# A change to a kernel

A Trainium2 kernel in raw Bass. Each change is traced through the code before it is run; then its result is given, and at the end why.

## The inputs

From the reference program:

~~~python
D_MODEL = 1024
BATCH = 1
SEQ = 512
DEPTH = 2
HEAD_DIM = 64
ROPE_THETA = 500000.0
ROT_DIMS = HEAD_DIM // 4
NORM_EPS = 1e-6
D_FF = 2816
Q_BLOCK = 128
MASK_BIG = 1e30
NSA_HEADS = 8
NSA_KV_GROUPS = 2
NSA_HPG = NSA_HEADS // NSA_KV_GROUPS
CMP_LEN = 32
CMP_STRIDE = 16
CMP_HIDDEN = 2 * HEAD_DIM
SEL_LEN = 64
SEL_TOPN = 16
SEL_LOCAL = 2
WIN_LEN = 512
DIL_HEADS = 8
DIL_PAIRS = ((128, 1), (512, 4), (2048, 16))
MLA_HEADS = 16
MLA_Q_RANK = 256
MLA_KV_RANK = 128
MLA_NOPE = 64
MLA_ROPE = 32
MLA_V = 64
NSA_Q_W = NSA_HEADS * HEAD_DIM
NSA_KV_W = NSA_KV_GROUPS * HEAD_DIM
NSA_GATE_W = 3 * NSA_HEADS
DIL_W = DIL_HEADS * HEAD_DIM
EVEN_IN_SPLITS = (NSA_Q_W,) + (NSA_KV_W,) * 6 + (NSA_GATE_W,) + (DIL_W,) * 3
EVEN_IN_W = sum(EVEN_IN_SPLITS)
EVEN_OUT_W = NSA_Q_W + DIL_W
MLA_IN_W = MLA_Q_RANK + MLA_KV_RANK + MLA_ROPE
N_EVEN = (DEPTH + 1) // 2
N_ODD = DEPTH // 2
CTX_LEN = 256
GRID_W = 64
N_MIXERS = 3
MIXER_POOL = 0
MIXER_ATTN = 1
MIXER_RET = 2
ATTN_HEADS = 8
def setup_inputs(seed=0):
    out = dict(first_inputs(seed))
    for name, value in second_inputs(seed + 1).items():
        if name != "x":
            out[name + "_2"] = value
    return out
def setup_inputs(seed=0):
    import zlib
    import numpy as np
    out = dict(_drawn_inputs(seed))
    spreads = {}
    factors = {'ffn1_norm': 4.299,
     'ffn2_norm': 4.75,
     'mix_norm': 6.912,
     'nsa_cmp_pos_k': 8.0,
     'nsa_cmp_pos_v': 2.686,
     'mla_q_norm': 8.0,
     'mla_kv_norm': 8.0,
     'final_norm': 2.759,
     'ctx_2': 5.181,
     'ada_b_2': 3.743,
     'pool_b_2': 8.0,
     'pool_scale_2': 3.966,
     'attn_q_gain_2': 8.0,
     'attn_k_gain_2': 8.0,
     'ffn_conv_b_2': 32.722}
    for name, (base, spread) in spreads.items():
        noise = np.random.default_rng([zlib.crc32(name.encode()), seed]).standard_normal(out[name].shape)
        drawn = base * np.exp(spread * noise) if base else spread * noise
        out[name] = jnp.asarray(drawn.astype(out[name].dtype))
    for name, factor in factors.items():
        out[name] = (out[name] * factor).astype(out[name].dtype)
    return out
~~~

## The kernel

This version passes the check below. Parts that the changes do not touch are left out, as marked.

~~~python
from contextlib import ExitStack
import concourse.bass as bass
from concourse import mybir
import numpy as np
F32 = mybir.dt.float32
F32R = mybir.dt.float32r
ALU = mybir.AluOpType
ACT = mybir.ActivationFunctionType
AX = mybir.AxisListType
P = 128
D_MODEL = 1024
KT = D_MODEL // P
# ... lines 13 to 16 left out
HD = 64
# ... lines 18 to 21 left out
CHUNK = 1024
EPS = 1e-6
CMP_LEN, CMP_STRIDE = 32, 16
N_CMP = SEQ // CMP_STRIDE - CMP_LEN // CMP_STRIDE + 1
# ... lines 26 to 39 left out
def rotation(rows, cos, sin, heads):
    cos[:], sin[:] = 1.0, 0.0
    for first, half, ang in heads:
# ... lines 43 to 45 left out
        for d in range(half):
            rows[first + half + d, first + d] = -1.0
            rows[first + d, first + half + d] = 1.0
# ... lines 49 to 79 left out
VECTOR_GROUPS = []
# ... lines 81 to 97 left out
        self.sem, self.planned = sem, 0
    def plan(self, n):
        first = self.planned
        self.planned += n
        return first
class Phase:
    def __init__(self, kind, first=0, n=0, half=0, norm=None, stream=None, mod=None, layer=None, wg=None, wu=None, wd=None,
                 xT=None, x_sig=None, T=None, xin=0, units=0, full=False, per_t=0, tab_in=0, work=None, mask=None, dim=0, heads=None,
                 later=(), ada=None):
        self.kind = kind
        self.first, self.n, self.half, self.norm, self.stream, self.mod, self.layer, self.wg = first, n, half, norm, stream, mod, layer, wg
        self.wu, self.wd, self.xT, self.x_sig, self.T, self.xin, self.units, self.full = wu, wd, xT, x_sig, T, xin, units, full
        self.per_t, self.tab_in, self.work, self.mask, self.dim, self.heads, self.later = per_t, tab_in, work, mask, dim, heads, later
        self.ada, self.before = ada, None
        self.side, self.pool, self.pool_out, self.ready, self.next = None, None, None, False, None
INPUTS = ("x", "ffn1_norm", "ffn1_w_gate", "ffn1_w_up", "ffn1_w_down", "ffn2_norm", "ffn2_w_gate", "ffn2_w_up",
          "ffn2_w_down", "mix_norm", "ev_w_in", "ev_w_out", "nsa_cmp_pos_k", "nsa_cmp_pos_v", "nsa_cmp_k_w1",
          "nsa_cmp_k_w2", "nsa_cmp_v_w1", "nsa_cmp_v_w2", "mla_w_in", "mla_q_norm", "mla_kv_norm", "mla_w_uq",
          "mla_w_ukv", "mla_w_out", "final_norm", "c_2", "ctx_2", "c_ctx_2", "ada_w_2", "ada_b_2", "norm_w_2",
          "pool_w_2", "pool_b_2", "pool_scale_2", "attn_w_qkv_2", "attn_q_gain_2", "attn_k_gain_2", "attn_w_o_2",
          "ffn_w_up_2", "ffn_conv_w_2", "ffn_conv_b_2", "ffn_w_down_2")
def build(nc, w, tables, out):
    ctx = ExitStack()
    with ctx:
# ... lines 122 to 136 left out
        w_raw = sb("w_raw", [P, SLOTS, CHUNK], F32)
        w_hi = sb("w_hi", [P, SLOTS, CHUNK], F32R)
        w_lo = sb("w_lo", [P, SLOTS, CHUNK], F32R)
# ... lines 140 to 149 left out
        ada = sb("ada", [P, 2, 2, 48], F32)
# ... lines 151 to 158 left out
        cond = sb("cond", [P, 2, KT], F32)
# ... lines 160 to 173 left out
        ada_raw = arena("ada_raw", [P, 3, CHUNK], F32, 53248)
        ada_acc = arena("ada_acc", [P, 2, 3 * CHUNK], F32, 65536)
        ada_turned = arena("ada_turned", [P, CHUNK], F32, 53248)
# ... lines 177 to 260 left out
        ada_full = [sem(f"ada_full{i}") for i in range(3)]
        ada_used = sem("ada_used")
# ... lines 263 to 265 left out
        x_done = sem("x_done")
# ... lines 267 to 282 left out
        trc_s = sem("trc_s")
# ... lines 284 to 344 left out
        phases = []
        bank_half = [0]
        def phase(kind, widths, **what):
            ph = Phase(kind, first=len(chunks), n=len(widths), half=bank_half[0], **what)
            ph.before = phases[-1] if phases else None
            chunks.extend(widths)
            phases.append(ph)
# ... lines 352 to 361 left out
        def x_state(stream):
            return {"x": (x_T, x_done, SEQ), "ctx": (ctx_T, c_done, CTX)}[stream]
        def norm_plan(ph, adds=KT - 1):
# ... lines 365 to 369 left out
        def side_plan(mod=None):
            side = Phase("side", mod=mod, xin=c_done.planned)
# ... lines 372 to 376 left out
        def pool_plan(tiles, v, sig, xT, T):
# ... lines 378 to 381 left out
            st.xin, st.pt0 = sig.planned, pt_s.plan(KT)
            sig.plan(KT)
            return st
        def ffn_phase(kind, wg, wu, wd, stream="x", side=None, pooled_sums=False, **what):
            ph = phase(kind, [CHUNK] * (3 * FT + (2 if kind == "conv_ctx" else 0)), wg=wg, wu=wu, wd=wd, stream=stream, **what)
            ph.xT, ph.x_sig, ph.T = x_state(stream)
            ph.xin = ph.x_sig.planned
            ph.hid = hid_ctx if kind == "conv_ctx" else hid
            if side is not None:
                ph.side = side_plan(*side)
            if kind != "conv_ctx":
                norm_plan(ph, KT if pooled_sums else KT - 1)
            ph.g0, ph.u0, ph.silu0 = gate_s.plan(FT), up_s.plan(FT), silu_s.plan(FT)
            ph.h0, ph.hh0, ph.hl0 = h_s.plan(FT), h_hi_s.plan(FT), h_lo_s.plan(FT)
            if ph.ada is not None:
                ph.used0, ph.full0 = ada_used.plan(27), ada_full[0].plan(16 * 8)
                ph.turn0, ph.part0 = ada_turn.plan(3 * ph.ada[2]), ada_parts.plan(3 * ph.ada[2])
                ph.sum0_ada, ph.trc0 = ada_sum.plan(1), trc_s.plan(1)
            ph.d0 = down_s.plan(KT - 1)
            ph.x_sig.plan(KT)
            if kind in ("conv_ffn", "conv_ctx"):
                ph.cv0, ph.cx0 = conv_s.plan(2 * FT), cx_s.plan(2 * FT)
            bank_half[0] ^= 4
# ... lines 405 to 408 left out
        x_done.plan(KT)
# ... lines 410 to 413 left out
        trc_s.plan(len(VECTOR_GROUPS))
# ... lines 415 to 423 left out
        def out_plan(ph, hi, lo):
# ... lines 425 to 428 left out
            x_done.plan(KT)
            bank_half[0] ^= 4
        def even_phase():
            ph = phase("even", [CHUNK] * 8 + [560] * 4 + [CHUNK] * 12 + [CHUNK] * 8, norm=("mix_norm", 0))
            ph.xT, ph.x_sig, ph.T, ph.xin = x_T, x_done, SEQ, x_done.planned
# ... lines 434 to 444 left out
            def pair(f, rows):
                return F_hi(f)[rows, :], F_r[rows, f, :]
            def head(f_q, f_k, side, v, out, need, gate=None):
                rows = slice(HD * side, HD * side + HD)
                return dict(q=pair(f_q, rows), k=pair(f_k, rows), v=v, out=out, gate=gate, need=ph.qk0 + need)
# ... lines 450 to 470 left out
        def mla_phase():
            ph = phase("mla", [832] * 4 + [768] * 4 + [CHUNK] * 2 + [CHUNK] * 8, norm=("mix_norm", 8))
            ph.xT, ph.x_sig, ph.T, ph.xin = x_T, x_done, SEQ, x_done.planned
# ... lines 474 to 485 left out
        def pool_phase():
            ph = phase("pool", [CHUNK] * 2)
            ph.xin = x_done.planned
# ... lines 489 to 491 left out
        for l in range(2):
            ffn_phase("ffn", w["ffn1_w_gate"][l], w["ffn1_w_up"][l], w["ffn1_w_down"][l],
                      norm=("ffn1_norm", 8 * l), ada=(l, 0, 2), side=((), None)[l])
# ... lines 495 to 498 left out
            ffn_phase("ffn", w["ffn2_w_gate"][l], w["ffn2_w_up"][l], w["ffn2_w_down"][l],
                      norm=("ffn2_norm", 8 * l), ada=(l, 3, 2 - l), side=(None, ((0, 1, 1),))[l])
        phases[-1].pool_out = pooled
        def v_at(first, it, step):
            return first if it is None else it * step + first
        def attn_phase():
            ph = phase("attn", [CHUNK] * 16 + [CHUNK] * 8)
            ph.x_sig, ph.xin = x_done, x_done.planned
            ph.ctx = conv_x.side
            ph.ctx.T = CTX
            ph.lat = Phase("lat", xT=x_T, x_sig=x_done, T=SEQ, xin=x_done.planned, mod=(1, 0, 0), half=ph.half)
# ... lines 510 to 533 left out
        prior = phases[-1]
        conv_c = conv_phase(0, "ctx", 1, "conv_ctx")
        conv_c.input = prior.side
        conv_c.xdone0 = x_done.planned
        xs = Phase("x_pool", xin=x_done.planned)
        xs.sq0, xs.sum0, xs.ss0, xs.root0, xs.rstd0 = sq_s.plan(2 * KT), sum_s.plan(2 * KT), ss_s.plan(2), root_s.plan(2), rstd_s.plan(2)
        x_done.plan(KT)
        conv_c.xs = xs
        conv_c.pool = pool_plan(tiles_x, 0, x_done, x_T, SEQ)
        conv_c.mm0 = pool_mm_s.plan(6)
        conv_x = conv_phase(0, "x", 0, side=((1, 0, 1),), pooled_sums=True)
        conv_x.ready = True
        conv_x.ss_bank = conv_x.half
        conv_x.nrm0, conv_x.aff0 = nrm_s.plan(KT), aff_s.plan(KT)
        conv_c.after = conv_x
# ... lines 549 to 551 left out
        ph = phase("store", [])
        ph.xin = x_done.planned
        ph.tv0, ph.vt0 = tv_s.plan(8), vt_s.plan(8)
# ... lines 555 to 583 left out
        def unit_step(k):
            return 7 + 3 * k // 2
        def ctx_down(b, k):
            return b + 2 * FT + 1 + k + (k >= 2)
        for i, ph in enumerate(phases):
            following = [x for x in phases[i + 1:] if x.kind != "pool"][:1]
            ph.next = following[0] if following and following[0].kind in ("ffn", "even", "mla") else None
        phases[-1].next = None
        block = ctx.enter_context(nc.Block())
        @block.sync
        def _(sp):
            def load(dst, src, what):
                sp.dma_start(dst, src).then_inc(what.sem, 16)
                what.plan(16)
            def load_rows(name, ap):
                g, row, n = VECTORS[name]
                load(vec_rows[row:row + n, g, :], ap, load_v if g == 0 else load_c)
            def chunk(n, src, it=None, step=0, shape=None):
                s = n % SLOTS
                if it is not None or n >= SLOTS:
                    sp.wait_ge(lo_made.sem, v_at(n - SLOTS + 1, it, step))
# ... lines 605 to 608 left out
                sp.dma_start(dst, src).then_inc(raw_full[s].sem, 16)
# ... lines 610 to 640 left out
            for ph in phases:
# ... lines 642 to 653 left out
                elif ph.kind in ("ffn", "conv_ffn"):
                    wg = ph.wg.rearrange("(k p) f -> p k f", p=P)
                    wu = ph.wu.rearrange("(k p) f -> p k f", p=P)
                    def gate_up(f, it=None):
                        at = bass.ds(v_at(f * P, it, 2 * P), P)
                        chunk(b + 2 * f, wg[:, :, at], it, 4)
                        chunk(b + 2 * f + 1, wu[:, :, at], it, 4)
                    def ada_load(u, i):
                        l, g0, _ = ph.ada
                        sp.wait_ge(ada_used.sem, v_at(ph.used0 + u + 1 - 3, i, 3))
                        rows = w["ada_w_2"][l].rearrange("(k p) f -> p k f", p=P)[:, bass.ds(v_at(-1, i, 1), 1), :]
                        at = (g0 + u) * CHUNK
                        sp.dma_start(ada_raw[:, u, :].unsqueeze(1), rows[:, :, at:at + CHUNK]).then_inc(ada_full[u].sem, 16)
                    for f in range(2):
                        gate_up(f)
                    if ph is phases[0]:
                        late_loads()
                    with sp.Fori(1, 9) as i:
                        gate_up(0, i)
                        if ph.ada is not None:
                            ada_load(0, i)
                        gate_up(1, i)
                        if ph.ada is not None:
                            ada_load(1, i)
                            ada_load(2, i)
                    with sp.Fori(9, FT // 2) as i:
                        gate_up(0, i)
                        gate_up(1, i)
                    first = b + 2 * FT
                    with sp.Fori(0, (FT - 2) // 4) as i:
                        for u in range(4):
                            chunk(first + u, ph.wd[bass.ds(i * (4 * P) + u * P, P), :], i, 4)
                    for k in (FT - 2, FT - 1):
                        chunk(first + k, ph.wd[k * P:(k + 1) * P, :])
                elif ph.kind == "even":
                    win = w["ev_w_in"][0].rearrange("(k p) f -> p k f", p=P)
                    for c in range(24):
# ... lines 691 to 693 left out
                        if c == 3:
                            sp.wait_ge(x_done.sem, ph.xin)
                            for dst, name, rows in ((rope[:, 0, :], "rope_cos", P), (rope[:, 1, :], "rope_sin", P),
# ... lines 697 to 702 left out
                                sp.dma_start(dst, tables[0:rows, a:a + width]).then_inc(tab_s.sem, 16)
                    for k in range(4):
                        chunk(b + 24 + k, w["ev_w_out"][0][k * P:(k + 1) * P, :])
                    sp.wait_ge(w_used.sem, b + 24)
                    for kv, name in enumerate(("nsa_cmp_k_w1", "nsa_cmp_v_w1")):
                        src = w[name][0].rearrange("(l d) h -> d l h", d=HD)
                        for g in range(2):
                            sp.dma_start(w1[HD * g:HD * g + HD, kv, :, :], src).then_inc(w1_s.sem, 16)
                    sp.dma_start(w2[:, 0, :], w["nsa_cmp_k_w2"][0]).then_inc(w1_s.sem, 16)
                    sp.dma_start(w2[:, 1, :], w["nsa_cmp_v_w2"][0]).then_inc(w1_s.sem, 16)
                    for k in range(4, KT):
                        chunk(b + 24 + k, w["ev_w_out"][0][k * P:(k + 1) * P, :])
                elif ph.kind == "mla":
# ... lines 716 to 718 left out
                    sp.wait_ge(x_done.sem, ph.xin)
                    for dst, name in ((rope_mla[:, 0, :], "mla_cos"), (rope_mla[:, 1, :], "mla_sin"),
                                      (swap_mla[:, :], "mla_swap"), (mask_mla[:, :], "causal")):
                        a, width = TABLES[name]
                        sp.dma_start(dst, tables[:, a:a + width]).then_inc(tab_s.sem, 16)
# ... lines 724 to 726 left out
                    for c in range(2):
                        chunk(b + 8 + c, w["mla_w_ukv"][0][:, c * CHUNK:(c + 1) * CHUNK])
                    for k in range(KT):
                        chunk(b + 10 + k, w["mla_w_out"][0][k * P:(k + 1) * P, :])
                elif ph.kind == "pool":
                    for c in range(2):
                        chunk(b + c, pool_w[:, 4 * c:4 * c + 4, :])
                elif ph.kind == "attn":
                    src = w["attn_w_qkv_2"][0].rearrange("(k p) f -> p k f", p=P)
                    for c in range(16):
# ... lines 737 to 739 left out
                        if c == 3:
                            sp.wait_ge(x_done.sem, ph.xin)
                            for dst, name in ((grid[:, 0, :], "grid_cos"), (grid[:, 1, :], "grid_sin"),
                                              (swap_att[:, :], "grid_swap"), (zeros[:, :], "zeros")):
                                a, width = TABLES[name]
                                sp.dma_start(dst, tables[:, a:a + width]).then_inc(tab_s.sem, 16)
                    for k in range(KT):
                        chunk(b + 16 + k, w["attn_w_o_2"][0][k * P:(k + 1) * P, :])
                elif ph.kind == "store":
                    dst = out[0].rearrange("(c p) f -> p c f", p=P)
                    for k in range(0, KT, 2):
                        sp.wait_ge(vt_s.sem, ph.vt0 + k + 2)
                        sp.dma_start(dst[:, :, k * P:(k + 2) * P], x_out[:, :, k * P:(k + 2) * P]).then_inc(out_s.sem, 16)
                    sp.wait_ge(out_s.sem, 16 * 4)
        @block.tensor
        def _(pe):
# ... lines 756 to 760 left out
            def w_ready(n, it=None, step=0):
                pe.wait_ge(lo_made.sem, v_at(n + 1, it, step))
            def rows_to_columns(g, bank):
                rows = VECTOR_GROUPS[g]
                nc.tensor.transpose(ps[:, bank, 0:rows], vec_rows[0:rows, g, :], ident[0:rows, 0:rows]).then_inc(tr_s.sem, 1)
# ... lines 766 to 769 left out
            for k in range(KT):
                if k % 4 == 0:
                    pe.wait_ge((load_x, load_y)[k // 4].sem, (load_x, load_y)[k // 4].planned)
                if k >= 4:
                    pe.wait_ge(x_done.sem, k - 3)
# ... lines 775 to 777 left out
            def late_turns():
                pe.wait_ge(load_c.sem, load_c.planned)
                for g in range(1, len(VECTOR_GROUPS)):
                    if g == 4:
                        pe.wait_ge(trc_s.sem, 2)
                    rows_to_columns(g, 5 + (g - 1) % 3)
                for k in range(KT):
                    turn = k + 4
                    if turn - 3 < 4:
                        pe.wait_ge(trc_s.sem, turn - 1)
# ... lines 788 to 888 left out
            def fold_ada(prev, bank, taken=True):
                pe.wait_ge(ada_parts.sem, prev.part0 + 3 * prev.ada[2])
# ... lines 891 to 896 left out
                if taken:
                    pe.wait_ge(trc_s.sem, prev.trc0 + 1)
# ... lines 899 to 913 left out
            for ph in phases:
                b = ph.first
                if ph.kind == "even":
                    half = ph.half
                    for g in range(6):
# ... lines 919 to 922 left out
                        for j in range(4):
# ... lines 924 to 926 left out
                            for kk in range(2):
# ... lines 928 to 930 left out
                                for t in range(3 if g == 2 else 4):
                                    if (g, k) == (0, 0):
                                        pe.wait_ge(x_done.sem, ph.xin - KT + t + 1)
# ... lines 934 to 1012 left out
                elif ph.kind == "mla":
                    half = ph.half
                    for j in range(4):
                        n = b + j
                        w_ready(n)
                        for kk in range(2):
                            k = 2 * j + kk
                            pe.wait_ge(a_lo_s.sem, ph.al0 + k + 1)
                            for t in range(4):
                                at, width = ((0, P), (P, P), (2 * P, P), (320, 96))[t]
                                if k == 0:
                                    pe.wait_ge(x_done.sem, ph.xin - KT + t + 1)
# ... lines 1025 to 1096 left out
                elif ph.kind == "pool":
                    for m in range(KT):
                        if m % 2 == 0:
                            pe.wait_ge(x_done.sem, ph.xin - KT + 5 + m // 2)
# ... lines 1101 to 1105 left out
                elif ph.kind == "attn":
# ... lines 1107 to 1157 left out
                    pe.wait_ge(x_done.sem, ph.xin - KT + 4)
                    for g in range(4):
                        T = CTX if g == 0 else SEQ
                        ready, ready0 = (c_lo_s, ph.ctx.lo0) if g == 0 else (a_lo_s, ph.lat.al0)
# ... lines 1162 to 1167 left out
                        for j in range(4):
                            n = b + 4 * g + j
                            w_ready(n)
                            for kk in range(2):
                                k = 2 * j + kk
                                pe.wait_ge(ready.sem, ready0 + k + 1)
# ... lines 1174 to 1187 left out
                elif ph.kind == "store":
                    for k in range(KT):
                        pe.wait_ge(x_done.sem, ph.xin - KT + k + 1)
                        if k == 0:
                            pe.wait_ge(x_done.sem, ph.xin)
# ... lines 1193 to 1197 left out
                if ph.kind in ("ffn", "conv_ffn", "conv_ctx"):
# ... lines 1199 to 1202 left out
                    def gate_up(f, it=None, peeled=False):
                        for side in range(2):
                            n = b + 2 * f + side
                            w_ready(n, it, 4)
                            s = n % SLOTS
                            bank = ps[:, half + 2 * (f % 2) + side, 0:T]
                            if side == 0 and f >= 2:
                                pe.wait_ge(free.sem, v_at(free0 + per * (f - 1), it, 2 * per))
                            for k in range(KT):
                                if peeled and side == 0:
                                    if ph.kind == "conv_ctx":
                                        pe.wait_ge(c_lo_s.sem, ph.input.lo0 + k + 1)
                                    else:
                                        pe.wait_ge(a_lo_s.sem, ph.al0 + k + 1)
                                last = three(bank, w_hi[:, s, k * P:(k + 1) * P], w_lo[:, s, k * P:(k + 1) * P],
                                             a_hi[:, k, 0:T], a_lo[:, k, 0:T], k == 0, k == KT - 1)
                            last.then_inc(w_used.sem, 1)
                    if ph.kind == "conv_ctx":
                        pe.wait_ge(x_done.sem, ph.xdone0 - KT + 2)
                        gate_up(0, peeled=True)
                        pe.wait_ge(x_done.sem, ph.xdone0 - KT + 4)
                        for f in range(1, FT):
                            gate_up(f)
                            if f == 2:
                                pe.wait_ge(x_done.sem, ph.xdone0)
# ... lines 1228 to 1259 left out
                        pe.wait_ge(trc_s.sem, ph.before.trc0 + 1)
# ... lines 1261 to 1273 left out
                    if ph.kind == "ffn":
                        if ph.pool_out is not None:
                            pe.wait_ge(pt_s.sem, ph.pool_out.pool.pt0 + 2)
# ... lines 1277 to 1294 left out
                    def down(k, it=None, first=False):
                        n = b + 2 * FT + k
                        w_ready(n, it, 4)
                        pe.wait_ge(h_lo_s.sem, v_at(ph.hl0 + k + 1, it, 4))
# ... lines 1299 to 1329 left out
        def split_hi(act, n, it=None, step=0):
# ... lines 1331 to 1333 left out
            act.wait_ge(raw_full[s].sem, v_at(16 * (n // SLOTS + 1), it, 16 * step // SLOTS))
            if it is not None or n >= SLOTS:
                act.wait_ge(w_used.sem, v_at(n - SLOTS + 1, it, step))
# ... lines 1337 to 1342 left out
        def split_lo(dve, n, it=None, step=0):
# ... lines 1344 to 1346 left out
            dve.wait_ge(hi_made.sem, v_at(n + 1, it, step))
# ... lines 1348 to 1356 left out
        def _(act):
            do = nc.scalar.activation
            def gained_input(ph):
                T, x = ph.T, ph.xT
                name, i0 = ph.norm
                for k in range(KT):
                    act.wait_ge(ph.x_sig.sem, ph.xin - KT + k + 1)
# ... lines 1364 to 1366 left out
            def square(ph, k, first=None):
                act.wait_ge(ph.x_sig.sem, ph.xin - KT + k + 1 if first is None else max(first, ph.xin - KT + k + 1))
# ... lines 1369 to 1381 left out
            def side_square(side, k):
                act.wait_ge(c_done.sem, side.xin - KT + k + 1)
# ... lines 1384 to 1396 left out
            def pool_affine(st, k, unit, gain):
# ... lines 1398 to 1401 left out
                do(st.tiles.into[:, k % 2, PAD:PAD + st.T], unit, ACT.Identity, scale=gain,
                   bias=ada[:, l, v, k:k + 1]).then_inc(pi_s.sem, 1)
# ... lines 1404 to 1406 left out
            def pool_result(st, m, t, src):
                v = st.mod[2]
                if m >= 2:
                    act.wait_ge(st.x_sig.sem, st.xin + m - 1)
# ... lines 1411 to 1460 left out
            act.wait_ge(trc_s.sem, 1)
            split_hi(act, 0)
            split_hi(act, 1)
            for ph in phases:
# ... lines 1465 to 1617 left out
                elif ph.kind in ("ffn", "conv_ffn", "conv_ctx"):
# ... lines 1619 to 1646 left out
                    def gated(f, it=None):
                        if ph.kind != "ffn":
                            for side, t in enumerate((t1, t2)):
                                if side == 0 and (f or it is not None):
                                    act.wait_ge(h_s.sem, v_at(ph.h0 + f, it, 2))
                                act.wait_ge(w_used.sem, v_at(b + 2 * f + side + 1, it, 4))
                                do(t[:, 0:T], ps[:, ph.half + 2 * (f % 2) + side, 0:T], ACT.Identity,
                                   scale=conv_column(1, side, f, it), bias=conv_column(3, side, f, it)).then_inc(conv_s.sem, 1)
                                if side == 0:
                                    act.wait_ge(cx_s.sem, v_at(ph.cx0 + 2 * f + 1, it, 4))
                                    do(t1[:, 0:T], t1[:, 0:T], ACT.Silu).then_inc(silu_s.sem, 1)
                        else:
                            act.wait_ge(gate_s.sem, v_at(ph.g0 + f + 1, it, 2))
                            do(t1[:, 0:T], t1[:, 0:T], ACT.Silu).then_inc(silu_s.sem, 1)
                    def hidden_hi(k, it=None):
                        act.wait_ge(h_s.sem, v_at(ph.h0 + k + 1, it, 4))
                        if k or it is not None:
                            act.wait_ge(w_used.sem, v_at(b + 2 * FT + k - 1, it, 4))
# ... lines 1665 to 1667 left out
                    def step(f, it=None):
                        split_hi(act, b + 2 * f + 2, it, 4)
                        split_hi(act, b + 2 * f + 3, it, 4)
                        if f == FT - 1:
                            hidden_hi(0)
                        gated(f, it)
# ... lines 1674 to 1687 left out
                    def x_squares(f):
                        xs = ph.xs
                        for k in (2 * f, 2 * f + 1) if f <= 3 else ():
                            act.wait_ge(x_done.sem, xs.xin - KT + k + 1)
# ... lines 1692 to 1750 left out
                    if ph is phases[0]:
                        for v, name in enumerate(("c_2", "c_ctx_2")):
                            do(cond[:, v, :], vec(name, 0, KT), ACT.Silu).then_inc(cond_s.sem, 1)
# ... lines 1754 to 1784 left out
        def _(dve):
# ... lines 1786 to 1854 left out
            def take_ada(prev, bank):
# ... lines 1856 to 1859 left out
                v.tensor_tensor(ada[:, l, 0:n, 8 * g0:8 * g0 + 24], ps[:, bank, 0:24 * n].rearrange("p (c j) -> p c j", c=n), bias,
                                ALU.add).then_inc(trc_s.sem, 1)
            def inverse_root(ph):
                if ph.before is not None and ph.before.ada is not None:
                    take_ada(ph.before, (ph.half + 5) % 8)
                    l, g0, _ = ph.before.ada
                    if (l, g0) == (0, 3):
                        dve.wait_ge(trc_s.sem, ph.before.trc0 + 1)
# ... lines 1868 to 1871 left out
                        v.tensor_tensor(pool_ab[:, :, 0, :], ada[:, 0, :, 16:24], gain, ALU.mult).then_inc(md_s.sem, 1)
# ... lines 1873 to 1875 left out
                    if (l, g0) == (1, 0):
                        dve.wait_ge(trc_s.sem, ph.before.trc0 + 1)
# ... lines 1878 to 1887 left out
            def attention(at, split0=0):
# ... lines 1889 to 1931 left out
                for u in range(at.units):
                    more = u + 1 < at.units
                    for j in range(0, per_t, 2):
# ... lines 1935 to 1938 left out
                        elif more:
# ... lines 1940 to 1945 left out
            def rest_out(ph, n0):
# ... lines 1947 to 1963 left out
                for m in range(KT):
# ... lines 1965 to 1969 left out
                    if ph.kind == "attn":
                        v.scalar_tensor_tensor(x_T[:, m, :], src, ada[:, 1, 0, 16 + m:17 + m], x_T[:, m, :], ALU.mult, ALU.add)\
                         .then_inc(x_done.sem, 1)
                    else:
                        v.tensor_tensor(x_T[:, m, :], src, x_T[:, m, :], ALU.add).then_inc(x_done.sem, 1)
                    if ph.next is not None and m >= 1:
                        gained_tile(ph.next, m - 1)
            own(v.memset(ones[:, :], 1.0))
            own(v.memset(eps[:, 0:1], EPS))
            own(v.memset(eps[:, 1:2], EPS * EPS))
            dve.wait_ge(load_x.sem, load_x.planned)
# ... lines 1981 to 1990 stand in the diff
                v.tensor_copy(cols[:, g, 0:rows], ps[:, bank, 0:rows]).then_inc(trc_s.sem, 1)
            for k in range(KT):
                dve.wait_ge(tr_s.sem, k + 1)
                v.tensor_copy(x_T[:, k, :], ps[:, 4 + k % 4, :]).then_inc(x_done.sem, 1)
# ... lines 1995 to 2003 left out
            for ph in phases:
                b = ph.first
                if ph.kind == "even":
# ... lines 2007 to 2046 left out
                    for g in range(2):
                        rows, n = slice(HD * g, HD * g + HD), slice(32 * g, 32 * g + N_CMP)
                        dve.wait_ge(ca_s.sem, ph.ca0 + 5 + g)
                        last = v.tensor_tensor(kc_lo[rows, n], ps[rows, g, 0:N_CMP], kc_hi[rows, n].bitcast(F32), ALU.subtract)
                    last.then_inc(cd_s.sem, 1)
                    dve.wait_ge(cm_s.sem, ph.cm0 + 9)
                    for c in range(4):
                        rows = slice(32 * c, 32 * c + 32)
                        last = v.tensor_copy(vc[rows, :, c * HD:(c + 1) * HD], ps[rows, 2, 0:P].rearrange("p (g d) -> p g d", g=2))
# ... lines 2056 to 2210 left out
                elif ph.kind in ("ffn", "conv_ffn", "conv_ctx"):
                    T, x, half = ph.T, ph.xT, ph.half
                    if ph.kind == "ffn":
# ... lines 2214 to 2218 left out
                        if ph.pool_out is not None:
                            st = ph.pool_out.pool
# ... lines 2221 to 2224 left out
                    else:
                        if ph.kind == "conv_ffn" and not ph.ready:
# ... lines 2227 to 2231 left out
                    def conv_column(j, side, f, it):
                        at = 2 * P + (ph.layer * 3 + j) * 2 * FT + side * FT + f
                        return cols[:, :, :].rearrange("p a b -> p (a b)")[:, bass.ds(v_at(at, it, 2), 1)]
                    def convolved(f, it):
                        for side, (t, mid, mid0) in enumerate(((t1, gate_s, ph.g0), (t2, up_s, ph.u0))):
                            src = ps[:, half + 2 * (f % 2) + side, :]
                            dve.wait_ge(conv_s.sem, v_at(ph.cv0 + 2 * f + side + 1, it, 4))
                            v.scalar_tensor_tensor(t[:, 1:T], src[:, 0:T - 1], conv_column(0, side, f, it), t[:, 1:T],
                                                   ALU.mult, ALU.add).then_inc(mid.sem, 1)
                            dve.wait_ge(mid.sem, v_at(mid0 + f + 1, it, 2))
                            v.scalar_tensor_tensor(t[:, 0:T - 1], src[:, 1:T], conv_column(2, side, f, it), t[:, 0:T - 1],
                                                   ALU.mult, ALU.add).then_inc(cx_s.sem, 1)
                    def scaled(f, it):
                        f2 = half + 2 * (f % 2)
                        if f or it is not None:
                            dve.wait_ge(h_s.sem, v_at(ph.h0 + f, it, 2))
                        dve.wait_ge(w_used.sem, v_at(b + 2 * f + 1, it, 4))
                        v.tensor_tensor(t1[:, 0:T], ps[:, f2, 0:T], rstd[:, 0:T], ALU.mult).then_inc(gate_s.sem, 1)
                        dve.wait_ge(w_used.sem, v_at(b + 2 * f + 2, it, 4))
                        v.tensor_tensor(t2[:, 0:T], ps[:, f2 + 1, 0:T], rstd[:, 0:T], ALU.mult).then_inc(up_s.sem, 1)
                        dve.wait_ge(up_s.sem, v_at(ph.u0 + f + 1, it, 2))
                    def gated(f, it=None):
                        if ph.kind == "ffn":
                            scaled(f, it)
                        else:
                            convolved(f, it)
                            dve.wait_ge(cx_s.sem, v_at(ph.cx0 + 2 * f + 2, it, 4))
                        dve.wait_ge(silu_s.sem, v_at(ph.silu0 + f + 1, it, 2))
                        if it is None:
                            v.tensor_tensor(ph.hid[:, f, 0:T], t1[:, 0:T], t2[:, 0:T], ALU.mult).then_inc(h_s.sem, 1)
                        else:
                            v.tensor_tensor(hid[:, bass.ds(it * 2 + f, 1), 0:T], t1[:, 0:T].unsqueeze(1), t2[:, 0:T].unsqueeze(1),
                                            ALU.mult).then_inc(h_s.sem, 1)
                    def hidden_lo(k, it=None):
                        dve.wait_ge(h_hi_s.sem, v_at(ph.hh0 + k + 1, it, 4))
# ... lines 2267 to 2269 left out
                        else:
                            v.tensor_tensor(hs_lo[:, k % 2, 0:T].unsqueeze(1), hid[:, bass.ds(it * 4 + k, 1), 0:T],
                                            hs_hi[:, k % 2, 0:T].bitcast(F32).unsqueeze(1), ALU.subtract).then_inc(h_lo_s.sem, 1)
                    def step(f, it=None):
                        split_lo(dve, b + 2 * f + 2, it, 4)
                        split_lo(dve, b + 2 * f + 3, it, 4)
                        if f == FT - 1:
                            hidden_lo(0)
                        gated(f, it)
                    def ada_row(u, it):
                        dve.wait_ge(ada_full[u].sem, v_at(ph.full0 + 16, it, 16))
                        dve.wait_ge(ada_used.sem, v_at(ph.used0 + u + 1, it, 3))
                        for c in range(ph.ada[2]):
                            acc = ada_acc[:, c, u * CHUNK:(u + 1) * CHUNK]
                            last = v.scalar_tensor_tensor(acc, ada_raw[:, u, :], cond[:, c, bass.ds(it, 1)], acc, ALU.mult, ALU.add)
                        last.then_inc(ada_used.sem, 1)
                    def ctx_taps(f, side):
                        t, src = ctx_t(f, side), ps[:, half + 2 * (f % 2) + side, :]
                        mid, mid0 = ((gate_s, ph.g0), (up_s, ph.u0))[side]
                        dve.wait_ge(conv_s.sem, ph.cv0 + 2 * f + side + 1)
                        v.scalar_tensor_tensor(t[:, 1:CTX], src[:, 0:CTX - 1], conv_column(0, side, f, None), t[:, 1:CTX],
# ... lines 2291 to 2306 left out
                    def x_rescale(k):
                        dve.wait_ge(pool_unit_s.sem, ph.pool.unit0 + k + 1)
                        v.scalar_tensor_tensor(x_T[:, k, :], x_T[:, k, :], vec("final_norm", k), x_rstd[:, 1, :],
                                               ALU.mult, ALU.mult).then_inc(x_done.sem, 1)
                    def x_add(m):
                        dve.wait_ge(pt_s.sem, ph.pool.pt0 + m + 1)
                        v.tensor_tensor(x_T[:, m, :], x_T[:, m, :], (t1, t2)[m % 2][:, :], ALU.add).then_inc(x_done.sem, 1)
                    if ph.kind == "conv_ctx":
                        st, nx = ph.pool, ph.after
                        for f in range(FT):
# ... lines 2317 to 2320 left out
                            if f == 3:
                                take_ada(ph.before, (half + 6) % 8)
                                dve.wait_ge(trc_s.sem, ph.before.trc0 + 1)
# ... lines 2324 to 2351 left out
                        for k in range(FT):
# ... lines 2353 to 2356 left out
                            elif k < FT - 2:
# ... lines 2358 to 2371 left out
                        for m in range(KT):
# ... lines 2373 to 2376 left out
                            v.scalar_tensor_tensor(ctx_T[:, m, :], ps[:, half + m // 2, CTX * (m % 2):CTX * (m % 2) + CTX],
                                                   ada[:, 0, 1, 40 + m:41 + m], ctx_T[:, m, :], ALU.mult, ALU.add).then_inc(c_done.sem, 1)
                        continue
                    gated(0)
                    if ph is phases[0]:
                        late_takes()
# ... lines 2383 to 2390 stand in the diff
                            ada_row(0, i)
                        step(2, i)
                        if ph.ada is not None:
                            ada_row(1, i)
                            ada_row(2, i)
                    with dve.Fori(8, (FT - 2) // 2) as i:
                        step(1, i)
                        step(2, i)
                    step(FT - 1)
                    def ada_turns(i):
                        if i >= ph.ada[2] * 3:
                            return
                        c, u = divmod(i, 3)
                        if i:
                            dve.wait_ge(ada_parts.sem, ph.part0 + i)
                        dve.wait_ge(ada_used.sem, ph.used0 + 27)
                        v.transpose(ada_turned[:, :], ada_acc[:, c, u * CHUNK:(u + 1) * CHUNK]).then_inc(ada_turn.sem, 1)
                        dve.wait_ge(ada_turn.sem, ph.turn0 + i + 1)
                        v.tensor_reduce(ada_part[:, c, 32 * u:32 * u + 32], ada_turned[:, :].rearrange("p (b q) -> p b q", q=32),
                                        AX.X, ALU.add).then_inc(ada_parts.sem, 1)
                    if ph.side is not None:
                        side_inverse(ph.side)
                    beneath = ph.side is not None and ph.side.mod is not None
                    if ph.ada is not None or beneath:
                        for u in range(FT - 2):
# ... lines 2416 to 2421 left out
                            if ph.ada is not None and u % 3 == 2:
                                ada_turns(u // 3)
                    else:
                        with dve.Fori(0, (FT - 2) // 4) as i:
# ... lines 2426 to 2431 left out
                    for m in range(KT):
# ... lines 2433 to 2436 left out
                        gain = 0.5 if ph.kind == "ffn" else ada[:, ph.layer, ph.mod[2], 40 + m:41 + m]
                        v.scalar_tensor_tensor(x[:, m, :], ps[:, (half + 4 + m) % 8, 0:T], gain, x[:, m, :],
                                               ALU.mult, ALU.add).then_inc(ph.x_sig.sem, 1)
                        if ph.next is not None and m >= 1:
                            gained_tile(ph.next, m - 1)
        @block.gpsimd
        def _(pool):
# ... lines 2444 to 2479 left out
            def side_squares(side):
                for k in range(KT):
                    pool.wait_ge(c_sq_s.sem, side.sq0 + k + 1)
                    if k == 0:
                        g.tensor_copy(spare(2), spare(0)).then_inc(c_sum_s.sem, 1)
                    else:
                        pool.wait_ge(c_sum_s.sem, side.sum0 + k)
# ... lines 2487 to 2492 stand in the diff
                    xs = ph.xs
                    for at in range(2 * KT):
                        k, i = divmod(at, 2)
                        pool.wait_ge(sq_s.sem, xs.sq0 + at + 1)
# ... lines 2497 to 2503 left out
                elif ph.kind == "attn":
# ... lines 2505 to 2510 left out
                elif ph.kind == "even":
# ... lines 2512 to 2515 left out
                elif ph.kind == "mla":
# ... lines 2517 to 2549 left out
~~~

## The check

Each version is built for the chip and then run in the instruction-level simulator with its race detector on. The run must end, and the outputs must be finite and agree with the reference within bounds. A version can fail by a data race, a semaphore race, a deadlock, NaN or inf, wrong values, a read of memory that it has not written, or a refusal by the build. The simulator fills memory that was never written with NaN and refuses most reads of bytes that still belong to an earlier tile.

## Change 1, to the kernel above

~~~diff
--- before.py
+++ after.py
@@ -1981,10 +1981,6 @@
             own(v.tensor_tensor(fold[:, :], ident[:, 0:32], ident[:, 32:64], ALU.add))
             own(v.tensor_tensor(fold[:, :], fold[:, :], ident[:, 64:96], ALU.add))
             own(v.tensor_tensor(fold[:, :], fold[:, :], ident[:, 96:128], ALU.add))
-            def clear_ada(n):
-                for u in range(3):
-                    v.memset(ada_acc[:, 0:n, u * CHUNK:(u + 1) * CHUNK], 0.0).then_inc(ada_used.sem, 1)
-            clear_ada(2)
             def take_columns(g, n, bank):
                 dve.wait_ge(tr_s.sem, n)
                 rows = VECTOR_GROUPS[g]
@@ -2383,8 +2379,6 @@
                         dve.wait_ge(cond_s.sem, 2)
                         own(v.tensor_tensor(x_scale[:, :], vec("final_norm", 0, KT), vec("final_norm", 0, KT), ALU.mult))
                         own(v.tensor_scalar(x_scale[:, :], x_scale[:, :], EPS, None, ALU.add))
-                    elif ph.ada is not None:
-                        clear_ada(ph.ada[2])
                     with dve.Fori(0, 8) as i:
                         step(1, i)
                         if ph.ada is not None:
@@ -2487,6 +2481,11 @@
                         g.tensor_tensor(spare(2), spare(2), spare(k % 2), ALU.add).then_inc(c_sum_s.sem, 1)
             for ph in phases:
                 if ph.kind in ("ffn", "conv_ffn"):
+                    if ph.ada is not None:
+                        if ph is not phases[0]:
+                            pool.wait_ge(x_done.sem, ph.xin)
+                        for u in range(3):
+                            g.memset(ada_acc[:, 0:ph.ada[2], u * CHUNK:(u + 1) * CHUNK], 0.0).then_inc(ada_used.sem, 1)
                     if ph.side is not None:
                         side_squares(ph.side)
                 elif ph.kind == "conv_ctx":
~~~

### Trace

1. Hunks, in order.
 - Startup on DVE: `clear_ada` and the call `clear_ada(2)` go. They were three memsets of `ada_acc[:, 0:2, u*1024:(u+1)*1024]`, each adding 1 to `ada_used`.
 - DVE feed-forward branch: the `elif ph.ada is not None: clear_ada(ph.ada[2])` goes, so later phases lose the same three memsets.
 - Pool loop: for `ffn`/`conv_ffn` with `ada`, Pool waits on `x_done >= ph.xin` (except in phase 0), then issues three memsets of the same slices, each adding 1 to `ada_used`.

2. Legality and total count. `ada_acc` is an SBUF arena tensor, F32, `[P, 2, 3*CHUNK]`. The Trainium skill lists memset among GpSimd operations and bars GpSimd only from PSUM, so the operand is legal. Nothing new is allocated. The plan is `ada_used.plan(27)`: 3 clears plus 3 rows over 8 trips gives 27. The total is unchanged, and `dve.wait_ge(ada_used.sem, ph.used0 + 27)` is still reached.

3. Does a cycle appear? In phase 0 Pool waits for nothing before the memsets. In later phases it waits on `x_done >= ph.xin`, the count planned by earlier phases. Those increments come from earlier phases and do not need this phase's memsets. Pool's earlier-phase work precedes in its queue and served those same phases. SP's `ada_load(0, 1)` waits for `used0 + 0 + 1 - 3 + 3 = used0 + 1`, which memset 0 supplies. No cycle is visible.

4. Do the Pool clears hit bytes still in use by an earlier phase? For `ffn2` of layer 0, Pool waits for all `x_done` increments planned so far, the last ones made by the DVE at the end of the preceding phase. The previous `ada_acc` readers are the `v.transpose` calls in `ada_turns`. Each is followed by the wait `ada_turn >= turn0+i+1` on the DVE, ahead of that phase's residual loop, which increments `x_sig`. Those reads are closed. Other arena tenants are in left-out lines, so nothing is claimed about them.

5. Rows by hand, with the phase base `used0 = 0`. `ada_row(u, it)` waits for `ada_used >= u + 1 + 3*it`, then reads and writes `ada_acc[:, c, u*1024:...]`, then adds 1.
 - it=0, u=0: wait for 1. Before this row only Pool increments exist, so memset 0 must be finished. The row then adds 1.
 - it=0, u=1: wait for 2. Intended: memsets 0 and 1.
 - it=0, u=2: wait for 3. Intended: all three memsets.
 - Middle trip it=4, u=1: wait for 14; last trip it=7, u=2: wait for 24, after 3 clears and 23 earlier rows in the full count 26.

6. Can the wait for 2 be met without memset 1? Memset 0 gives 1; row 0 passes and adds 1; the value is 2. Row 1 may then pass with memset 1 unfinished. Likewise memset 0 plus rows 0 and 1 gives 3, which admits row 2 with memset 2 unfinished. In the old code clears and rows shared the DVE queue, all clears issued before any row and completing ahead of it. Now two engines increment the same semaphore.

7. Is there another edge that orders row 0 after memsets 1 and 2? Row 0 also waits on `ada_full[0]`, whose load SP issued after `ada_used >= 1`: again memset 0 only. Between row 0 and row 1 the DVE runs `step(2, i)`, with waits on `hi_made`, `w_used`, `up_s`, `silu_s`, `h_s`. None of these printed waits is fed by the Pool clears. Row 1's own `ada_full[1]` load waits for `ada_used >= 2`, which has the same ambiguity. No printed edge closes it.

8. Does timing hide it? In phase 0 Pool can clear during startup, so the actual values are probably right. In later phases the clears start at `x_done >= xin` while the DVE has `gated(0)` and `step(1, 0)` first, so values probably hold there too. Timing is not an ordering: by the printed lines row 0's increment and memsets 1 and 2's increments are unordered, and the wait for 2 can be met by either set.

9. The remaining wait: SP's `ada_load(1, 1)` waits for 2 and `ada_load(2, 1)` for 3, and inherits the ambiguity. At i=2, u=0 it waits for 4, meant as 3 clears plus row 0, yet memset 0 and 1 plus rows 0 and 1 also give 4; row 0 is included either way.

10. Weighing. The certain fault on every schedule is `ada_used` incremented by Pool and DVE without order, met by `dve.wait_ge(ada_used.sem, v_at(ph.used0 + u + 1, it, 3))` at u=1 in phase 0. A data race on `ada_acc` slices 1 and 2 is its consequence. Wrong values are least likely. The forecast is a semaphore race on `ada_used`.

Verdict before the run: it fails with a semaphore race (chance of passing: 9 in 100).

### Result

The version failed with a semaphore race.

~~~text
SemaphoreRace: DVE (I-17644) increments semaphore 114:ada_used from 30 to 31 and is not ordered after SP (I-21618)'s wait for it >= 29, which can be met by Pool (I-21249) (incremented it to 29) and also by this update: on hardware the wait may pass after either.
~~~

## Trying a fix

Step 9 found it: with `used0` 27, `ada_load(1, 1)` waits for 29; Pool clears make 28 to 30, and row 0 makes 31, ordered only behind 28. The repair must order every row after all three clears; an SP wait before the loads does, through `ada_full[0]`.

~~~diff
--- before.py
+++ after.py
@@ -669,4 +669,6 @@
                     if ph is phases[0]:
                         late_loads()
+                    if ph.ada is not None:
+                        sp.wait_ge(ada_used.sem, ph.used0 + 3)
                     with sp.Fori(1, 9) as i:
                         gate_up(0, i)
~~~

No row can add to `ada_used` before its first load lands, and that load now follows all three clears. Row 0's increment is therefore ordered after those counted by the waits for 28 and 29, and slices 1 and 2 are clear before rows 1 and 2. Counts stay at 27. SP holds back chunks `b + 4` onward until the clears, likely without a cycle. Arena tenants on left-out lines, overwritten earlier than before, remain the chief risk. Chance of passing: 83 in 100.

The patched version failed with a data race.

~~~text
RaceCondition: Single-core race (core 0)
READ(ada_part_85) without proper synchronization with prior op WRITE(ada_raw_82) that updates ada_full1 to 272, but this READ only waited on ada_full1 >= 256. The prior op is SDMA packets on HWDGE queue of SP (qSPDynamicHW) engines 0,1,2,3,4,5,6,7,8,9,10,11,12,13,14,15 (#260 on engine 0).
Prior Instruction I-631 :  SP DMACopy out=[dt.float32@ada_raw_82_set+1024:[[3072, 128], [1, 1024]], R64[SP_bcreg0_lo:SP_bcreg0_hi]] in=[dt.float32@in_ada_w_2_set:R[SP_tmp_629][[6144, 128], [1, 1024]], R64[SP_bcreg0_lo:SP_bcreg0_hi]] queue=qSPDynamicHW mode=Copy oob_is_err=True cce_op=AluOpType.bypass single_packet=False ant_dge_precooked=True  update:S[ada_full1]+=16
[cut]
~~~

### A second try, on top of the first

The semaphore race no longer shows; a fault it hid does, and the first patch fell short of it. The message, cut, has a read of `ada_part` unordered with the SP load into `ada_raw[:, 1, :]` that brings `ada_full1` to 272. Each `ada` phase adds 128, so 272 is the third phase's first load, and `ada_part` likely shares those bytes; the read is likely in `fold_ada`. Formerly `ada_load` waited for a DVE clear issued after `gated(0)`, hence after the DVE had consumed that fold. Removing `clear_ada(ph.ada[2])` lost this edge: Pool's `x_done` wait ends before it. SP must wait for `h_s` at `ph.h0 + 1`, the increment of `gated(0)`'s last instruction, which directly preceded the old clear. Waiting on Pool instead would also delay `side_squares`.

~~~diff
--- before.py
+++ after.py
@@ -671,4 +671,6 @@
                     if ph.ada is not None:
                         sp.wait_ge(ada_used.sem, ph.used0 + 3)
+                        if ph is not phases[0]:
+                            sp.wait_ge(h_s.sem, ph.h0 + 1)
                     with sp.Fori(1, 9) as i:
                         gate_up(0, i)
~~~

The wait gives the three `ada_raw` loads of each later phase the place behind `gated(0)` that the old clear gave them. Only the DVE adds to `h_s`, in order, and no count changes. `gated(0)` needs chunks issued before the wait, so no cycle is visible. The Pool clears still run earlier than the old ones, and a tenant of `ada_acc` on a left-out line in the last such phase could still race. Chance of passing: 84 in 100.

The patched version passed the check.

The run confirms both waits together, though not on a chip; no run tested the `h_s` wait alone. The patch cures both faults and keeps the clears on Pool. It gives up SP's early issue of chunks `b + 4` and `b + 5`, now held until `gated(0)` in later phases. The second try guessed at left-out lines: that `ada_part` shares those bytes and is read in `fold_ada`, and that the DVE takes that fold ahead of `gated(0)`. The "must" of each try is too strict. Row 0's increment could also have been ordered after the waits it might meet, or the clears given a semaphore of their own, and any edge that follows the last read of `ada_part` could stand in for `h_s`.

## Why change 1 failed

An update that a wait does not count, but that could meet it, must be ordered after that wait, or after the increments that the wait counted. Before the change, DVE made every increment of `ada_used` in queue order, so each value had one meaning.

The second fault has its own rule: a signal that moves to another engine no longer covers what the old engine had finished before giving it, unless the new engine is ordered after that work too. The old clear also told SP that the bytes were free.

DVE's own row waits had the same ambiguity: a late memset 1 could erase a row's sum. Whether a chip ever lags that far is not run.

The trace in hindsight. Steps 6 and 7 decided the first fault, and step 9 found that SP's load waits share it.

Step 10 is false in where it is met: "met by `dve.wait_ge(ada_used.sem, ...)` at u=1 in phase 0". The message names SP's wait, in the second phase with `ada`. Why the first phase was not named, the printed lines do not show.

Step 4 asked what the Pool clears might overwrite, but not what the DVE clear had held back. Its reasoning covers `ada_acc` only; the second fault is in the loads into `ada_raw`.

The counts of steps 2 and 5 hold: 27 = 3+24, last row wait 24, 26 increments before the last row.

Step 8's timing is a guess, though 29 and 30 did come before DVE's 31. The `ada_acc` race of step 10 was not reported by any run; in the patched version the rows follow all three clears through SP's wait and `ada_full[0]`.

To carry over. When an instruction moves to another engine but keeps incrementing a semaphore that the consumer also increments, list for each wait every mix of the two engines' increments that reaches its value, including the waits of the DMA issuer. Then list what the old engine had finished before that instruction, and give each waiter that relied on it a new edge where no other edge still covers it.
